# A change to a kernel

A Trainium2 kernel in raw Bass. Each change is traced through the code before it is run; then its result is given, and at the end why.

## The inputs

From the reference program:

~~~python
D_MODEL = 1024
BATCH = 1
SEQ = 256
DEPTH = 2
GRID_W = 64
CTX_LEN = 256
D_MIX = 1024
HEAD_DIM = 64
EPS = 1e-6
A_GROUPS = 4
A_WIDTH = A_GROUPS * HEAD_DIM
CHUNK = 128
B_HEADS = 8
B_KV_HEADS = 2
B_GROUP = B_HEADS // B_KV_HEADS
B_WIDTH = B_HEADS * HEAD_DIM
B_KV_WIDTH = B_KV_HEADS * HEAD_DIM
Q_BLOCK = 128
ATTN_SCALE = HEAD_DIM ** -0.5
ROPE_THETA = 10000.0
HALF_ROT = HEAD_DIM // 2
ROPE_FREQS = HALF_ROT // 2
C_HEADS = 4
C_WIDTH = C_HEADS * HEAD_DIM
M_CHUNK = 128
F_BIAS_LO = 3.0
F_BIAS_HI = 6.0
SPLIT_SIZES = (A_WIDTH, A_WIDTH, A_WIDTH,
               B_WIDTH, B_KV_WIDTH, B_KV_WIDTH, B_WIDTH,
               C_WIDTH, C_WIDTH, C_WIDTH, C_WIDTH, C_WIDTH, 4 * C_HEADS)
D_IN = 3 * A_WIDTH + 2 * B_WIDTH + 2 * B_KV_WIDTH + 5 * C_WIDTH + 4 * C_HEADS
N_MIXERS = 4
N_HEADS = D_MODEL // HEAD_DIM
RMS_EPS = 1e-6
NEG_INF = -1e30
ATTN_QBLOCK = 128
MOBA_BLOCK = 256
MOBA_TOPK = 3
MOBA_QCHUNK = 32
MLA_HEADS = N_HEADS
MLA_Q_LORA = 3 * D_MODEL // 8
def setup_inputs(seed=0):
    out = dict(first_inputs(seed))
    for name, value in second_inputs(seed + 1).items():
        if name != "x":
            out[name + "_2"] = value
    return out
def setup_inputs(seed=0):
    import zlib
    import numpy as np
    out = dict(_drawn_inputs(seed))
    spreads = {}
    factors = {'b_ada': 4.994,
     'g_norm': 6.622,
     'b_s': 8.0,
     'g_q': 8.0,
     'g_k': 8.0,
     'g_head': 8.0,
     'norm_mix_2': 5.507,
     'norm_final_2': 2.846,
     'b_q_norm_2': 8.0,
     'b_kv_norm_2': 8.0,
     'ffn_conv_b_2': 3.706}
    for name, (base, spread) in spreads.items():
        noise = np.random.default_rng([zlib.crc32(name.encode()), seed]).standard_normal(out[name].shape)
        drawn = base * np.exp(spread * noise) if base else spread * noise
        out[name] = jnp.asarray(drawn.astype(out[name].dtype))
    for name, factor in factors.items():
        out[name] = (out[name] * factor).astype(out[name].dtype)
    return out
~~~

## The kernel

This version passes the check below. Parts that the changes do not touch are left out, as marked.

~~~python
from contextlib import ExitStack
import numpy as np
import concourse.bass as bass
from concourse import mybir
F32 = mybir.dt.float32
F32R = mybir.dt.float32r
ALU = mybir.AluOpType
ACT = mybir.ActivationFunctionType
AXX = mybir.AxisListType.X
P = 128
D = 1024
KD = D // P
SEQ, CTX = 256, 256
# ... lines 14 to 28 left out
    at = 0
    for name, n in (("b_ada", 48), ("g_norm", 16), ("g_final", 8), ("norm_mix", 16), ("norm_ffn", 16),
                    ("norm_final", 8), ("q_norm", 3), ("kv_norm", 2), ("g_head", 4), ("conv_b", 44),
                    ("conv_w", 132), ("cond", 16), ("g_qk", 4)):
        VEC[name] = at
        at += n
    return at
NVEC = _vec_layout()
CON = {}
def _con_layout():
# ... lines 39 to 45 stand in the diff
    return at
NCON = _con_layout()
def shape_constants():
    c = np.zeros((P, NCON), np.float32)
    def put(name, a, rows=slice(0, P)):
        lo, hi = CON[name]
        c[rows, lo:hi] = a
    i, j = np.arange(P)[:, None], np.arange(P)[None, :]
    put("ident", (i == j))
    put("cond_rows", (i % 32 == j)[:, 0:2])
    put("blk", (i // 64 == j // 64))
    put("low", np.where(j <= i, 0, NEG))
    put("up", np.where(j >= i, 0, NEG))
    put("low01", j <= i)
    row = np.arange(P)
    gate_row, max_row = row % 64 < 16, (row % 64 >= 32) & (row % 64 < 48)
    used = (gate_row | max_row)[:, None]
    put("chunk_of", used & (row[:, None] % 16 // 4 == np.arange(4)))
    put("head_of", used & (row[:, None] % 4 == np.array(HEAD_ORDER)))
    put("row_gate", gate_row[:, None])
    put("row_one", max_row[:, None])
    put("row_sign", (gate_row.astype(np.float32) - max_row)[:, None])
    put("up01", j >= i)
    def rot(half):
# ... lines 70 to 76 stand in the diff
    put("duprot", np.concatenate([np.take(r16, 64 * kv + np.arange(P) % 64, axis=1) for kv in range(2)], 1))
    t = np.arange(SEQ)
    f16 = (np.float32(THETA) ** (-np.arange(16, dtype=np.float32) / 16)).astype(np.float32)
    d = np.arange(P) % 64
    pos = np.where(d[:, None] < 32, t[None] // GRID_W, t[None] % GRID_W).astype(np.float32)
    ang = pos * f16[d % 16][:, None]
    put("cos1", np.cos(ang))
    put("sin1", np.sin(ang))
# ... lines 85 to 91 stand in the diff
    put("sinm", np.sin(ang))
    return c
ADA, IN, OUT, QKV, WO_A, LAT, UQ, UKV, WO_B, FFN_ORDER = 12, 13, 4, 12, 4, 3, 3, 2, 4, 33
def ffn_order():
    order = [("gate", 0), ("up", 0)]
    for c in range(NF):
        if c + 1 < NF:
            order += [("gate", c + 1), ("up", c + 1)]
# ... lines 100 to 103 left out
IN_NAMES = (("ck", "bkv", "cv", "bq0", "bq1", "cq", "au", "av", "az", "bz0", "bz1", "cz", "co"),
# ... lines 105 to 122 left out
    def raises(self, key, by=1):
        sem = self.sem(key[0])
        self.value[key[0]] += by
        assert key not in self.reached, key
        self.reached[key] = self.value[key[0]]
        return sem, by
    def when(self, key):
        return self.sem(key[0]), 1 if self.known is None else self.known[key]
    def due(self, eng, *keys):
        points = []
        for key in keys:
            while not isinstance(key, list) and key in self.alias:
                key = self.alias[key]
            if isinstance(key, list):
                points += self.due(eng, *key)
            elif key is not None:
                sem, value = self.when(key)
                who = (str(eng.engine), key[0])
                if self.seen.get(who, 0) < value:
                    self.seen[who] = value
                    points.append((sem, value))
        return points
class Use:
    def __init__(self, mem, name, n, fill, free, before):
        self.mem, self.empty = mem, before
        kind = name.rstrip("0123456789")
        self.full = (f"{kind}_filled_by_{fill}", name, n)
        self.read = {who: (f"{kind}_read_by_{who}", name, n) for who in free}
        self.freed = list(self.read.values())
class Buffer:
    def __init__(self, name, mem):
        self.name, self.mem, self.n, self.before = name, mem, 0, []
    def take(self, fill, free):
        u = Use(self.mem, self.name, self.n, fill, free, self.before)
        self.n += 1
        self.before = u.freed
        return u
# ... lines 160 to 162 left out
    def take(self, fill, free=("dve",)):
        self.n += 1
        return self.buffers[(self.n - 1) % len(self.buffers)].take(fill, free)
# ... lines 166 to 171 left out
class Piece:
    pass
def program(nc, known, stream, vecs, con, x_in, gate_w, gate_b, b_s, w_s, last_gain, out):
    with ExitStack() as ctx:
        sg = Signals(nc, ctx, known)
        raises, when, due, alias = sg.raises, sg.when, sg.due, sg.alias
# ... lines 178 to 188 left out
        PROJ = sb("PROJ", [P, 21 * T])
# ... lines 190 to 222 left out
        def con_(name):
            return C[:, CON[name][0]:CON[name][1]]
# ... lines 225 to 230 left out
        def spread(ap, n, to):
            return ap.unsqueeze(2).broadcast_to([ap.shape[0], n, to])
        def factor(i):
            return flat(KDUP[:])[:, SEQ * i:SEQ * (i + 1)]
# ... lines 235 to 237 left out
        ident = con_("ident")
# ... lines 239 to 249 left out
        SPARE = Ring("spare", [PROJ[:, 6144 + 512 * i:6656 + 512 * i] for i in range(4)])
# ... lines 251 to 256 left out
        class Chunk:
            pass
        in_ring = []
        def take(n, split=True, at=None):
            got = []
            for j in range(n):
                c = Chunk()
                c.i = len(chunks)
                if at is None:
                    r = len(in_ring) % RAW
                    c.raw = raw[r]
                    c.loaded = (f"raw{r}_loaded", c.i)
                    c.before = in_ring[-RAW] if len(in_ring) >= RAW else None
                    in_ring.append(c)
                else:
                    c.raw = at[j]
                    c.loaded = (f"borrowed{c.i}_loaded", c.i)
                    c.before = None
                c.used = None
                c.split = split
                if split:
                    c.s = len(split_list)
                    c.w = (whi[c.s % SPLIT], wlo[c.s % SPLIT])
                    c.hi = [("weight_hi_made", c.s, h) for h in range(2)]
                    c.lo = [("weight_lo_made", c.s, h) for h in range(2)]
                    split_list.append(c)
                chunks.append(c)
                got.append(c)
            return got
# ... lines 286 to 316 left out
        def keep_clock(e, bank, n, *after):
            for point in due(e, ("ones_set",), *after):
                e.wait_ge(*point)
            for _ in range(n):
# ... lines 321 to 331 left out
        class AdaPair:
            def __init__(self, l, i, cs, room):
                self.l, self.i, self.cs, self.room = l, i, cs, room
                for c in cs:
                    c.used = ("ada_chunk_used", c.i)
            def take(self, ring, copied_by="dve"):
                self.row, self.turned = ring.take("pe", (copied_by,)), ring.take("pe", ("dve",))
            def multiply(self, e, n):
                c, row = self.cs[n], self.row
# ... lines 341 to 348 left out
            def copy_rows(self, e, who="dve"):
                for point in due(e, self.cs[0].used, self.cs[1].used):
                    e.wait_ge(*point)
                copy_out(who, self.room, self.row.mem[:]).then_inc(*raises(self.row.read[who]))
            def turn(self, e):
                for point in due(e, self.row.freed, self.turned.empty, ("ident_loaded",)):
                    e.wait_ge(*point)
                for j, src in enumerate((2, 3, 0, 1) if self.i < 4 else range(4)):
                    mm = nc.tensor.matmul(self.turned.mem[:, 2 * j:2 * j + 2], self.room[:, P * src:P * (src + 1)],
                                          con_("cond_rows"), start=True, stop=True, skip_group_check=True)
# ... lines 359 to 382 left out
        class AdaBeside:
# ... lines 384 to 386 left out
            def take_step(self, n):
                if n % 2 == 0 and n // 2 < len(self.pairs):
                    self.pairs[n // 2].take(self.ring)
            def split_first(self, e, who):
                pass
            def pe_step(self, e, n):
                if n % 2 == 0 and n > 0:
                    self.pairs[n // 2 - 1].turn(e)
                if n < 2 * len(self.pairs):
                    self.pairs[n // 2].multiply(e, n % 2)
            def step(self, e, who, n):
                if who == "dve":
                    if n % 2 == 0 and n > 0:
                        self.pairs[n // 2 - 1].add_bias(e)
                    if n % 2:
                        self.pairs[n // 2].copy_rows(e)
                split = split_hi if who == "act" else split_lo
                if n == self.steps - 2:
                    split(e, self.after.s + 0.5)
# ... lines 406 to 549 left out
        def norm(name, src, nk, n, width, ready, gain, shift=None, dst=0, op_free=None, in_place=False,
                 gain_ready=None):
# ... lines 552 to 715 left out
        def scaled_operand(name, src, nk, gain, ready, op_free, lo, dst=0, summed=None, gain_ready=None, given_by=None):
# ... lines 717 to 860 left out
        def fm_jobs(c, n, who, evict, first_token=0, order=range(KD)):
# ... lines 862 to 868 left out
        def tm_parts(c, lo, n, tts, at=0, first_token=0):
# ... lines 870 to 875 left out
        def copy_out(who, ins_out, ins_in, func=ACT.Copy, scale=1.0):
# ... lines 877 to 879 left out
        def projections(l, op_block, chunks_in):
            n = T if l == 0 else SEQ
            cs = dict(zip(IN_NAMES[l], chunks_in))
# ... lines 883 to 987 left out
        class HeadNorms:
# ... lines 989 to 1003 left out
            def scale(self, b):
                l, (at, m, g, ready), st = self.l, self.blocks[b], stage(f"qk{self.l}_scale")
                t, tot = self.t[b], self.ring.take("pe", ("act",))
                def pe(e):
                    for point in due(e, t.full, tot.empty, ("constants_loaded",)):
                        e.wait_ge(*point)
                    nc.tensor.matmul(tot.mem[:, 0:m], con_("blk"), t.mem[:, 0:m], start=True, stop=True).then_inc(
# ... lines 1011 to 1028 left out
            def rotate_keys(self):
# ... lines 1030 to 1033 left out
                def pe(e):
                    kn = proj(KB)[:, 0, :]
                    for kv in range(2):
# ... lines 1037 to 1039 left out
                        nc.tensor.matmul(turned[kv].mem[:, 0:SEQ], con_("duprot")[:, half], kn[:, 0:SEQ], start=True,
                                         stop=True).then_inc(*raises(turned[kv].full))
                        nc.tensor.matmul(plain[kv].mem[:], con_("dup")[:, half], kn, start=True, stop=True).then_inc(
                            *raises(plain[kv].full))
                def dve(e):
                    for kv in range(2):
                        tv = t.mem[:, SEQ * kv:SEQ * (kv + 1)]
                        for point in due(e, turned[kv].full):
                            e.wait_ge(*point)
                        nc.vector.tensor_tensor(tv, turned[kv].mem[:, 0:SEQ], con_("sin1"), ALU.mult).then_inc(
# ... lines 1050 to 1057 left out
                        nc.vector.tensor_tensor(KDUP[:, kv, 0:SEQ], KDUP[:, kv, 0:SEQ], tv, ALU.add).then_inc(
                            *(raises(t.read["dve"]) if kv else tick("dve")))
                st.pe, st.dve = pe, dve
            def rotate(self, b):
                l, (at, m, g, ready), st, t = self.l, self.blocks[b], stage(f"q{self.l}_rotate"), self.t[b]
                turned = self.ring.take("pe", ("dve",))
                x = proj(at)[:, 0, 0:SEQ]
                self.q_ready[b] = t.freed
                def pe(e):
                    for point in due(e, ("head_scaled", l, b), turned.empty):
                        e.wait_ge(*point)
                    nc.tensor.matmul(turned.mem[:, 0:SEQ], con_("rot16"), x, start=True, stop=True).then_inc(
                        *raises(turned.full))
                def dve(e):
                    for point in due(e, turned.full):
                        e.wait_ge(*point)
                    nc.vector.tensor_tensor(t.mem[:, 0:SEQ], turned.mem[:, 0:SEQ], con_("sin1"), ALU.mult).then_inc(
                        *raises(turned.read["dve"]))
                    nc.vector.tensor_tensor(x, x, con_("cos1"), ALU.mult).then_inc(*tick("dve"))
                    for point in due(e, turned.freed):
                        e.wait_ge(*point)
                    e.wait_ge(*ticked("dve"))
                    nc.vector.tensor_tensor(x, x, t.mem[:, 0:SEQ], ALU.add).then_inc(*raises(t.read["dve"]))
                st.pe, st.dve = pe, dve
        GAIN_ROW, ROWS = PROJ[:, 0:D], [PROJ[:, D + 512 * i:D + 512 * (i + 1)] for i in range(4)]
        MASK = [GWH[:, i].rearrange("p k n -> p (k n)") for i in range(2)]
        class CausalPairs:
# ... lines 1085 to 1089 left out
            def take_step(self, n):
                what, p = n
                if what == "score":
                    self.S[p] = [b.take("pe", ("act",)) for b in banks[2:4]]
                    self.E[p] = [b.take("act", ("pe",)) for b in tile.buffers[2 * (p % 4):2 * (p % 4) + 2]]
                    self.E[p][0].freed[:] = [self.E[p][1].read["pe"]]
                if what == "turn":
                    self.T[p] = [b.take("pe", (self.turned_by,)) for b in banks[4:6]]
                    self.full[p] = [(f"turned_by_{self.turned_by}", self.name, p)]
                    for r in range(2):
                        self.T[p][r].freed[:] = self.full[p]
                if what == "weigh":
                    self.O[p] = ORBANK.take("pe", ("act", "dve"))
            def block(self, k):
                return self.O[k].freed
            def pe_step(self, e, n):
# ... lines 1106 to 1145 left out
            def step(self, e, who, n):
                (self.act_step if who == "act" else self.dve_step)(e, *n)
# ... lines 1148 to 1196 left out
            def pool_step(self, e, n):
                what, p = n
                if what == "norm":
                    for point in due(e, ("sum_inverted", self.name, p)):
                        e.wait_ge(*point)
                    for r in range(2):
                        for b, (at, n) in enumerate(((0, P), (P, SEQ))):
                            x, i = self.E[p][r].mem[:, at:at + n], 2 * b + r
                            nc.gpsimd.tensor_tensor(x, x, STAT[:, p, 1, i:i + 1].broadcast_to([P, n]), ALU.mult).then_inc(
                                *raises(("p_normed", self.name, p, r) if b else ("p_part_normed", self.name, p, r)))
        class HeadPairs:
# ... lines 1208 to 1214 left out
            def take_step(self, j):
                if j < self.n:
                    self.S.append([r.take("pe", ("act",)) for r in self.rings])
                    self.E.append([tile.take("act", ("pe",)) for _ in range(2)])
                if self.lag <= j < self.n + self.lag:
                    i = j - self.lag
                    self.T.append([r.take("pe", (who,)) for r, who in zip(PAIR_TURNED, ("dve", "act"))])
                    self.O.append(self.last_outs.get(i, OPAIR).take("pe", ("dve",)))
                    e, t = self.E[i], self.T[i]
                    self.full.append([(f"turned_by_{who}", self.name, i) for who in ("dve", "act")])
                    e[0].freed[:] = [e[1].read["pe"]]
                    for r in range(2):
                        t[r].freed[:] = [self.full[i][r]]
# ... lines 1228 to 1238 left out
            def turn(self, e, j):
# ... lines 1240 to 1257 left out
            def pe_step(self, e, j):
                if j < self.n:
                    self.scores(e, j)
                if self.lag <= j < self.n + self.lag:
                    self.turn(e, j - self.lag)
# ... lines 1263 to 1294 left out
            def pool_step(self, e, j):
                n = self.blocks[j][3] * P
                for point in due(e, ("sum_inverted", self.name, j)):
                    e.wait_ge(*point)
                for r in range(2):
                    x = self.E[j][r].mem[:, 0:n]
                    nc.gpsimd.tensor_tensor(x, x, STAT[:, j % 8, 1, r:r + 1].broadcast_to([P, n]),
                                            ALU.mult).then_inc(*raises(("p_normed", self.name, j, r)))
# ... lines 1303 to 1314 left out
            def step(self, e, who, j):
                if who == "act":
                    if j < self.n:
                        self.exps(e, j)
                    if self.lag <= j < self.n + self.lag:
                        self.take_turned(e, "act", j - self.lag)
                    return
                if j < self.n:
                    self.maxima(e, j)
                if self.inverted < j <= self.n:
                    self.invert(e, j - 1)
                if self.lag <= j < self.n + self.lag:
                    self.take_turned(e, "dve", j - self.lag)
# ... lines 1328 to 1447 left out
        class Recurrent:
# ... lines 1449 to 1533 left out
            def running_maxima(self):
# ... lines 1535 to 1541 left out
                def dve(e):
# ... lines 1543 to 1557 left out
                    nc.vector.tensor_tensor(self.L.mem[:].rearrange("p (t s) -> p t s", s=P),
                                            self.S1.unsqueeze(1).broadcast_to([P, TT, P]),
                                            spread(con_("chunk_of"), TT, P), ALU.mult).then_inc(*raises(self.L.full))
# ... lines 1561 to 1605 left out
            def row_maxima(self):
# ... lines 1607 to 1614 left out
                def dve(e):
# ... lines 1616 to 1624 left out
                    nc.vector.tensor_tensor(self.Z.mem[:].rearrange("p (h t) -> p h t", t=P),
                                            self.S2.unsqueeze(1).broadcast_to([P, 4, P]),
                                            spread(con_("head_of"), 4, P), ALU.mult).then_inc(*raises(self.Z.full))
# ... lines 1628 to 1701 left out
            def begin(self, tt):
# ... lines 1703 to 1734 left out
                def dve(e):
                    for d, mask in ((0, "up"), (1, "low")):
                        for point in due(e, u.D[d].full, u.e[d].empty, ("constants_loaded",)):
                            e.wait_ge(*point)
                        nc.vector.tensor_tensor(u.e[d].mem[:].rearrange("p (h t) -> p h t", t=P),
                                                u.D[d].mem[:].rearrange("p (h t) -> p h t", t=P),
                                                con_(mask).unsqueeze(1).broadcast_to([P, 4, P]), ALU.add).then_inc(
# ... lines 1742 to 1762 left out
            def finish(self, tt):
                st, l, u = stage(f"chunk{self.l}_finish"), self.l, self.units[tt]
                A = [banks[2 + r].take("pe", ("dve",)) for r in range(2)]
# ... lines 1766 to 1773 left out
                def pe(e):
# ... lines 1775 to 1784 left out
                    mm.then_inc(*raises(A[1].full))
                def dve(e):
# ... lines 1787 to 1793 left out
                    for r in range(2):
                        w = weight(0, r).unsqueeze(3).broadcast_to([P, 2, 2, HD])
# ... lines 1796 to 1800 left out
                    for r in range(2):
                        nc.vector.tensor_tensor(DEN[:, r], DEN[:, r],
                                                v(A[r])[:, :, HD].rearrange("p (d j) -> p d j", j=2),
                                                ALU.add).then_inc(*tick("dve"))
                    for r in range(2):
                        nc.vector.tensor_tensor(X4[:, r], X4[:, r], v(A[r])[:, :, 0:HD], ALU.add).then_inc(
                            *raises(A[r].read["dve"]))
                    for point in due(e, A[1].freed):
# ... lines 1809 to 1824 left out
        class RecurrentOut:
# ... lines 1826 to 1832 left out
            def square(self):
                st, l, n, ng = stage(f"recurrent{self.l}_square"), self.l, self.n, self.ng
                self.sq = [large.take("act", ("dve",)) for _ in range(2)]
# ... lines 1836 to 1868 left out
            def turn(self):
                st, l = stage(f"recurrent{self.l}_turn"), self.l
                self.bank = [self.ring.take("pe", ("dve",)) for _ in range(2)]
# ... lines 1872 to 1912 left out
        def w_out_product(l, cs, op_block, gate):
            n = T if l == 0 else SEQ
            jobs = []
            for i, c in enumerate(cs):
# ... lines 1917 to 1929 left out
            s.limit = cs[-1].s + 3
            return s
        def added(name, cs, op_block, lo):
            jobs = []
            for i, c in enumerate(cs):
# ... lines 1935 to 1939 left out
            s.limit = cs[-1].s + 3
            return s
        class Parts:
            def __init__(self, product):
                self.product = product
            def take_step(self, n):
                pass
            def pe_step(self, e, n):
                i, ks = n
                if ks is not None:
                    self.product.fill_part(e, self.product.jobs[i], ks)
            def step(self, e, who, n):
                i, ks = n
                if ks is None:
                    self.product.empty_bank(e, who, self.product.jobs[i])
            def pool_step(self, e, n):
                pass
        class Jobs:
            def __init__(self, product, apart=False):
                self.product, self.apart = product, apart
            def take_step(self, n):
                pass
            def pe_step(self, e, n):
                what, i = n
                if what == "fill":
                    self.product.fill_bank(e, self.product.jobs[i])
                if what == "together":
                    for k in range(KD):
                        for j in i:
                            self.product.fill_part(e, self.product.jobs[j], (k,))
            def step(self, e, who, n):
                what, i = n
                if what == who:
                    self.product.empty_bank(e, who, self.product.jobs[i], ahead=who == "act" or not self.apart)
                if what == "low" and who == "dve":
                    self.product.split_next(e, who, self.product.jobs[i])
            def pool_step(self, e, n):
                pass
        def in_turn(s, plan, first):
            for what, n in plan:
                what.take_step(n)
            def pe(e):
                for what, n in plan:
                    what.pe_step(e, n)
            def act(e):
                first.split_first(e, "act")
                for what, n in plan:
                    what.step(e, "act", n)
            def dve(e):
                first.split_first(e, "dve")
                for what, n in plan:
                    what.step(e, "dve", n)
            def pool(e):
                for what, n in plan:
                    what.pool_step(e, n)
            s.pe, s.act, s.dve, s.pool = pe, act, dve, pool
        QKV_ORDER = ("q0", "k0", "v0", "q1", "k1", "q2", "k2", "q3", "k3", "v1", "v2", "v3")
        def moba_qkv(op_block, columns_ready, lo):
# ... lines 1998 to 2000 left out
            for name, c in zip(QKV_ORDER, take(QKV)):
                i = 4 * "qkv".index(name[0]) + int(name[1])
# ... lines 2003 to 2018 left out
            s.pair = [jobs[s.at[f"{c}{g}"]].u.freed for c in "qk" for g in range(4)]
            s.v_ready = [jobs[s.at[f"v{g}"]].u.freed for g in range(4)]
            s.qk, s.v = view, values
            return s
        def rotate(name, n_groups, group, nb, lhsT, cos, sin, ready, tables_ready=None):
            s = Piece()
            bank, t = {}, {}
            cs = [x.unsqueeze(1).broadcast_to([x.shape[0], nb, SEQ]) for x in (cos, sin)]
            s.ready = [[(f"{name}_rotated", i)] for i in range(n_groups)]
            def blocks_of(m):
                return m[:, 0:nb * SEQ].rearrange("p (a b) -> p a b", b=SEQ)
            def take_step(n):
                what, i = n
                if what == "turn":
                    bank[i] = ORBANK.take("pe", ("dve",))
                    t[i] = SPARE.take("dve", ("dve",))
                    alias[(f"{name}_rotated", i)] = t[i].read["dve"]
            def pe_step(e, n):
                what, i = n
                if what == "turn":
                    for point in due(e, ready(i), bank[i].empty):
                        e.wait_ge(*point)
                    nc.tensor.matmul(blocks_of(bank[i].mem), lhsT, group(i), start=True,
                                     stop=True).then_inc(*raises(bank[i].full))
            def step(e, who, n):
                what, i = n
                if who == "act":
                    return
                tv = blocks_of(t[i].mem)
                if what == "turn":
                    for point in due(e, bank[i].full, t[i].empty, tables_ready):
                        e.wait_ge(*point)
                    nc.vector.tensor_tensor(tv, blocks_of(bank[i].mem), cs[1], ALU.mult).then_inc(
                        *raises(bank[i].read["dve"]))
                else:
                    for point in due(e, bank[i].freed, (f"{name}_times_cos", i)):
                        e.wait_ge(*point)
                    nc.vector.tensor_tensor(group(i), group(i), tv, ALU.add).then_inc(*raises(t[i].read["dve"]))
            def pool_step(e, n):
                what, i = n
                if what == "turn":
                    for point in due(e, bank[i].full, tables_ready):
                        e.wait_ge(*point)
                    nc.gpsimd.tensor_tensor(group(i), group(i), cs[0], ALU.mult).then_inc(
                        *raises((f"{name}_times_cos", i)))
# ... lines 2064 to 2069 stand in the diff
                                     lo, summed=total, given_by=wo)
            op_block = operand.block
            r = factor(0)
            HH = [OPH[:, 2 * i:2 * i + 2, hidden:hidden + SEQ] for i in range(2)]
            HL = [OPL[:, 2 * i:2 * i + 2, hidden:hidden + SEQ] for i in range(2)]
            s = stage(f"ffn{l}")
            order = [(what, c, take(1)[0]) for what, c in ffn_order()]
            first = order[0][2]
            by = {(what, c): ch for what, c, ch in order}
# ... lines 2079 to 2091 left out
            rr = r.unsqueeze(1).broadcast_to([P, 2, SEQ])
# ... lines 2093 to 2262 left out
        def mla_q(which, factor_ready):
            jobs, at = [], sum(UQ_BLOCKS[:which.start])
            nbs = UQ_BLOCKS[which]
            for c, nb in zip(take(len(nbs)), nbs):
                for a in range(0, nb, 2):
# ... lines 2268 to 2271 left out
                    def evict(e, u, at=at, m=m):
                        for point in due(e, factor_ready):
                            e.wait_ge(*point)
                        nc.vector.scalar_tensor_tensor(
                            QN[:, at:at + m, :], u.mem[:, 0:m * SEQ].rearrange("p (a b) -> p a b", b=SEQ), 96 ** -0.5,
                            factor(3).unsqueeze(1).broadcast_to([P, m, SEQ]), ALU.mult,
# ... lines 2278 to 2281 left out
        def mla_k(factor_ready):
            c, = take(1)
            jobs = []
            for a in range(0, 8, 2):
                parts = [(c, lambda m, j=j: m[:, j * SEQ:(j + 1) * SEQ], 2,
                          lambda k, b=a + j: (cols(c, k, b * P, P, 1024), op(3 + k, 0, SEQ))) for j in range(2)]
                def evict(e, u, a=a):
                    for point in due(e, factor_ready):
                        e.wait_ge(*point)
                    rr = factor(2).unsqueeze(1).broadcast_to([P, 2, SEQ])
# ... lines 2292 to 2309 left out
        def mla_shared_key(ready, factor_ready):
            s = Piece()
# ... lines 2312 to 2314 left out
            def pe(e):
                for point in due(e, ready, bank.empty):
                    e.wait_ge(*point)
                nc.tensor.matmul(bank.mem[:, 0:SEQ], con_("rot16"), kr, start=True, stop=True).then_inc(
                    *raises(bank.full))
            def dve(e):
                for point in due(e, bank.full, t.empty):
                    e.wait_ge(*point)
                nc.vector.tensor_tensor(t.mem[:, 0:SEQ], bank.mem[:, 0:SEQ], con_("sinm"), ALU.mult).then_inc(
                    *raises(bank.read["dve"]))
            def pool(e):
                for point in due(e, bank.freed):
                    e.wait_ge(*point)
                nc.gpsimd.tensor_tensor(kr, kr, con_("cosm"), ALU.mult).then_inc(*tick("pool"))
# ... lines 2329 to 2332 left out
                nc.gpsimd.tensor_tensor(kr, kr, factor(0), ALU.mult).then_inc(*raises(("shared_key_given",)))
# ... lines 2334 to 2339 left out
        for i, at in enumerate(((None, area[0]), (area[1], area[2]), (area[3], area[4]), (None, None))):
# ... lines 2341 to 2346 left out
        for l in range(2):
# ... lines 2348 to 2398 left out
            else:
# ... lines 2400 to 2429 left out
                hn.rotate(0)
# ... lines 2431 to 2437 left out
            for tt in order:
# ... lines 2439 to 2441 left out
                if b:
                    hn.rotate(b - 1)
# ... lines 2444 to 2451 left out
            hn.rotate(3)
            mo = RecurrentOut(l, pr, rc.last)
            mo.square()
            if l == 0:
# ... lines 2456 to 2460 left out
                mo.turn()
# ... lines 2462 to 2469 left out
            else:
# ... lines 2471 to 2473 left out
                between = {0: lambda: (job("co_0"), gm.mix(), mo.turn(), mo.join_gates(), at.invert_first(), gm.gate()), 1: mo.gate,
                           4: lambda: weights_ahead(wo_chunks[0].s + 1)}
            kinds = ((0, 0, 4), (SEQ, 2, 2)) if l == 0 else ((0, 0, 4),)
            blocks = [(p, q0 + qt * P, kb0, nkb) for p in range(4) for q0, kb0, nkb in kinds for qt in range(2)]
# ... lines 2478 to 2481 left out
            y_keys = [[] for _ in range(8)]
# ... lines 2483 to 2518 left out
            for j, (p, *_) in enumerate(blocks):
# ... lines 2520 to 2527 left out
        def plain_norm(name, gains, k0, ready, op_free, in_place=False):
            return norm(name, x_block, KD, SEQ, D, ready, lambda v, k: vec(gains, k0 + k), op_free=op_free,
                        in_place=in_place)
        low, high = 0, SEQ
        class Extra:
            def __init__(self, pes, acts, dves, pools={}):
                self.pes, self.acts, self.dves, self.pools = pes, acts, dves, pools
            def take_step(self, n):
                pass
            def pe_step(self, e, n):
                if n in self.pes:
                    self.pes[n](e)
            def step(self, e, who, n):
                todo = self.acts if who == "act" else self.dves
                if n in todo:
                    todo[n](e)
            def pool_step(self, e, n):
                if n in self.pools:
                    self.pools[n](e)
# ... lines 2547 to 2605 left out
        def first_final_act(e):
            for i, name in enumerate(("ident", "low")):
                nc.scalar.activation(MASK[i], con_(name), ACT.Copy).then_inc(
# ... lines 2609 to 2611 left out
        def first_final_dve(e):
            pass
        normalised_stage("first_final", op0, first_final_act, first_final_dve, lambda e: (sum1.pool(e), sum2.pool(e)))
        qkv = moba_qkv(op0.block, [("moba_columns",)], high)
        alias[("moba_columns",)] = fbank.read["dve"]
        def mix0_act(e):
            inverse_root(e, "first_final", factor(0), sum1.tot.mem[:, 0:SEQ], 1.0 / D, sum1.full, sum1.tot.read["act"])
            inverse_root(e, "norm_mix0", factor(1), factor(1), 1.0 / D, sum2.tot.read["dve"], ("mix0_log",))
        def mix0_dve(e):
            r = factor(1)
            for point in due(e, ("factor_made", "first_final"), sum2.full):
                e.wait_ge(*point)
            nc.vector.tensor_tensor(r, factor(0), factor(0), ALU.mult).then_inc(*raises(("mix0_squared",)))
# ... lines 2625 to 2629 left out
            nc.vector.tensor_tensor(r, r, factor(0), ALU.mult).then_inc(*raises(("mix0_factor",)))
            e.wait_ge(*when(("mix0_factor",)))
            nc.vector.tensor_tensor(factor(2), con_("cos2"), factor(1), ALU.mult).then_inc(*raises(("moba_cos",)))
            nc.vector.tensor_tensor(factor(3), con_("sin2"), factor(1), ALU.mult).then_inc(*raises(("moba_sin",)))
        def x_normed(e):
            for k in range(KD):
                for point in due(e, op0.block(k), sum1.sq[k // 2].full, sum2.sq[k // 2].full, ("factor_made", "first_final")):
                    e.wait_ge(*point)
                x = x_block(k)
                nc.vector.scalar_tensor_tensor(x, x, vec("g_final", k), factor(0), ALU.mult,
                                               ALU.mult).then_inc(*raises(("x_normed", k)))
# ... lines 2641 to 2648 stand in the diff
                         lambda p: [rt.ready[p // 2], rt.ready[4 + p // 2]], lambda p: qkv.v_ready[p // 2],
                         "act", "dve", low)
        moba = stage("moba")
# ... lines 2652 to 2669 stand in the diff
                W(0, range(4, 5)), W(1, range(0, 2)), t_(7), w_(6), W(0, range(5, 6)), W(1, range(2, 4)), w_(7),
                W(0, range(6, 8)), W(0, None), W(1, range(4, 8)), W(1, None)]
        in_turn(moba, [item for items in plan for item in items], qkv)
        ff = ffn(0, wo, qkv.used, high, low)
        sumx = PairedSquares("norm_mix1", ("act", "dve"))
        op1 = scaled_operand("norm_mix1", x_block, KD, lambda k: vec("norm_mix", KD + k), ff.block, ff.operand_used,
                             high, summed=sumx, given_by=ff)
        normalised_stage("norm_mix1", op1, lambda e: None, lambda e: None, sumx.pool)
# ... lines 2678 to 2686 left out
        def mix1_act(e):
            inverse_root(e, "norm_mix1", factor(0), sumx.tot.mem[:, 0:SEQ], 1.0 / D, sumx.full, sumx.tot.read["act"])
        def mix1_dve(e):
            for point in due(e, sumx.tot.read["act"]):
                e.wait_ge(*point)
            nc.vector.tensor_scalar(factor(1), sumx.tot.mem[:, 0:SEQ], EPS / D, EPS * EPS, ALU.mult,
# ... lines 2693 to 2705 left out
        def latent_dve(total, out):
            def dve(e):
# ... lines 2708 to 2710 left out
                nc.vector.scalar_tensor_tensor(out, total.tot.mem[:, 0:SEQ], 1.0 / width, factor(1), ALU.mult,
# ... lines 2712 to 2718 left out
        mix1 = Extra({KVC: lambda e: turn_factor("mla", fbank2, factor(2), e, ("factor_made", "kv_norm")),
                      QF: lambda e: sumq.add(e, range(3)), KEY: key.pe, SX: sumx.add,
                      KVS: lambda e: sumkv.add(e, range(2))},
                     {X1: mix1_act, KVF: latent_act(sumkv, factor(2)), QF: latent_act(sumq, factor(3)),
                      A0: made[0][0], A1: made[1][0], A2: made[2][0]},
                     {X1: mix1_dve, KVF: latent_dve(sumkv, factor(2)),
                      KVC: lambda e: take_columns("mla", fbank2, 2, e), QF: latent_dve(sumq, factor(3)), KEY: key.dve,
# ... lines 2726 to 2741 left out
        rq = rotate("mla_rotate", 4, lambda i: QN[:, block_of[f"r{i}"]:block_of[f"r{i}"] + 1, :], 1, con_("rot16"),
                    con_("cosm"), con_("sinm"), lambda i: given[f"r{i}"])
        rows, few_rows = lambda r: slice(64 * r, 64 * r + 64), lambda p, r: slice(64 * (p % 2) + 32 * r,
                                                                                 64 * (p % 2) + 32 * r + 32)
        at = CausalPairs("mla", [lambda p, r: (QN[rows(r), block_of[f"n{p}"], :], KN[rows(r), p, :]),
                                 lambda p, r: (QN[few_rows(p, r), block_of[f"r{p // 2}"], :], lat(5)[few_rows(p, r)])],
                         lambda b, h: V3[:, b, h * HD:(h + 1) * HD],
                         lambda p: [given[f"n{p}"], rq.ready[p // 2], mk[p // 2].u.freed, ("shared_key_given",)],
                         lambda p: [mv[2 * (p // 4) + t].u.freed for t in range(2)], "dve", "pe", high)
# ... lines 2751 to 2754 left out
        L, (J, K, V_) = (lambda i: full(Jobs(la), i)), (
            lambda i, name=name: full(Jobs(mj, True), MLA_ORDER.index(f"{name}{i}")) for name in "QKV")
        Ra, Rb = (lambda i, what=what: [(rq, (what, i))] for what in ("turn", "add"))
        M = lambda i: [(mix1, i)]
        Z = lambda name: [(Jobs(mj, True), ("low", MLA_ORDER.index(name)))]
        sc, mx, ex, n_, tu, tk, we, ou = (lambda p, what=what: [(at, (what, p))] for what in (
            "score", "max", "exp", "norm", "turn", "turned", "weigh", "out"))
        W = lambda i, ks: [(beside, (i, ks))]
        plan = [[(Jobs(la), ("together", (0, 1)))], M(SX), L(0)[1:], M(A0), L(1)[1:], M(A1), M(X1), L(2)[:1], M(KVS), M(KVF), L(2)[1:], M(A2), K(0), M(KVC), M(QF), M(KEY), J(0), Ra(0), K(1),
                Rb(0), J(1),
                sc(0), mx(0), ex(0), K(2), Ra(1), K(3), Rb(1), n_(0), J(2), Z("K3"),
                sc(1), mx(1), ex(1), J(3), n_(1), Z("Q2"),
                sc(2), mx(2), ex(2), tu(0), tk(0), Ra(2), V_(0), n_(2), Rb(2), V_(1),
                sc(3), mx(3), ex(3), tu(1), tk(1), J(4), n_(3), we(0), ou(0), V_(2),
                sc(4), mx(4), ex(4), tu(2), tk(2), J(5), Z("Q5"), n_(4), we(1), ou(1), Ra(3), V_(3),
                sc(5), mx(5), Rb(3), ex(5), tu(3), tk(3), J(6), Z("V3"), n_(5), we(2), ou(2),
                sc(6), mx(6), ex(6), tu(4), tk(4), W(0, range(0, 2)), n_(6), Z("Q6"), we(3), ou(3), W(0, range(2, 3)),
                sc(7), mx(7), ex(7), tu(5), tk(5), W(1, range(0, 2)), n_(7), we(4), ou(4), W(0, range(3, 4)),
# ... lines 2773 to 2775 left out
        plan = [item for items in plan for item in items]
        in_turn(mla, plan, la)
# ... lines 2778 to 2782 left out
        def _(sp):
# ... lines 2784 to 2816 left out
        def _(pe):
# ... lines 2818 to 2821 left out
        def _(act):
# ... lines 2823 to 2826 left out
        def _(dve):
# ... lines 2828 to 2831 left out
        def _(pool):
# ... lines 2833 to 2845 left out
def lay_out(i):
# ... lines 2847 to 2866 left out
    qkv = a["a_w_qkv_2"][0]
    n = QKV // 3
    qkv_order = [n * "qkv".index(name[0]) + int(name[1]) for name in
                 ("q0", "k0", "v0", "q1", "k1", "q2", "k2", "q3", "k3", "v1", "v2", "v3")]
    s += [blocks(qkv, 256)[qkv_order], blocks(a["a_w_o_2"][0], 256)]
# ... lines 2872 to 2874 left out
        return np.stack([part[what][c] for what, c in ffn_order()])
# ... lines 2876 to 2900 left out
    return {
# ... lines 2902 to 2906 left out
        "gate_b": np.broadcast_to(a["b_gates"][None], (P, 2, 16)),
        "b_s": np.broadcast_to(b_s, (2, 2, 2, HD, P)).reshape(2, 2, P, P).transpose(2, 0, 1, 3),
        "w_s": a["w_s"].transpose(0, 3, 1, 2),
        "last_gain": np.broadcast_to(a["norm_final_2"], (P, D)),
# ... lines 2911 to 2920 left out
~~~

## The check

Each version is built for the chip and then run in the instruction-level simulator with its race detector on. The run must end, and the outputs must be finite and agree with the reference within bounds. A version can fail by a data race, a semaphore race, a deadlock, NaN or inf, wrong values, a read of memory that it has not written, or a refusal by the build. The simulator fills memory that was never written with NaN and refuses most reads of bytes that still belong to an earlier tile. The race detector takes semaphore waits and drains, with what follows from them, as order. Queue order serves between TensorE's matmuls and transposes, except in the row-tile case below; on another engine it does not order a compute instruction's write after an earlier compute instruction's read, whatever the distance. It also counts as data races, when nothing orders them, two engines on one PSUM bank and 32-partition quadrant, reads included; two matmuls from different row tiles of one tiling mode into one bank and quadrant; and two Pool instructions in which different Q7 cores both read or both write the same 16 partitions, the cores being counted from each operand's start partition. A wait on an engine's compute instruction covers its earlier compute instructions. Most reads of SBUF or PSUM bytes last written under another tensor's name are refused, padding included.

## Change 1, to the kernel above

~~~diff
--- before.py
+++ after.py
@@ -39,7 +39,7 @@
     at = 0
     for name, n in (("ident", 128), ("cond_rows", 2), ("blk", 128), ("low", 128), ("up", 128), ("low01", 128), ("up01", 128), ("chunk_of", 4), ("head_of", 4),
                     ("row_gate", 1), ("row_one", 1), ("row_sign", 1),
-                    ("rot16", 128), ("rot32", 128), ("dup", 256), ("duprot", 256),
+                    ("rot16", 128), ("dup", 256), ("duprot", 256),
                     ("cos1", 256), ("sin1", 256), ("cos2", 256), ("sin2", 256), ("cosm", 256), ("sinm", 256)):
         CON[name] = (at, at + n)
         at += n
@@ -70,7 +70,6 @@
         first = (j % (2 * half)) < half
         return np.where(first & (i == j + half), -1.0, 0.0) + np.where(~first & (i == j - half), 1.0, 0.0)
     put("rot16", rot(16))
-    put("rot32", rot(32))
     dup = [(i == 64 * kv + j % 64).astype(np.float32) for kv in range(2)]
     put("dup", np.concatenate(dup, 1))
     r16 = rot(16).astype(np.float32)
@@ -85,7 +84,7 @@
     inv = (np.float32(THETA) ** (-np.arange(0, 64, 2, dtype=np.float32) / 64)).astype(np.float32)
     ang = t[None].astype(np.float32) * inv[np.arange(P) % 32][:, None]
     put("cos2", np.cos(ang))
-    put("sin2", np.sin(ang))
+    put("sin2", np.where(d[:, None] < 32, -1.0, 1.0) * np.sin(ang))
     inv = (np.float32(THETA) ** (-np.arange(0, 32, 2, dtype=np.float32) / 32)).astype(np.float32)
     ang = t[None].astype(np.float32) * inv[np.arange(P) % 16][:, None]
     put("cosm", np.cos(ang))
@@ -2064,6 +2063,48 @@
             s.pool_step = pool_step
             s.take_step, s.pe_step, s.step = take_step, pe_step, step
             return s
+        def swap_by_dma(name, n_groups, group, cos, sin, ready, tables_ready):
+            s = Piece()
+            t = {i: SPARE.take("dma", ("dve",)) for g in range(n_groups // 2) for i in (g, g + n_groups // 2)}
+            cs = [x.unsqueeze(1).broadcast_to([P, 2, SEQ]) for x in (cos, sin)]
+            s.ready = [t[i].freed for i in range(n_groups)]
+            def swapped(i):
+                return [(f"{name}{i}_swapped", h) for h in range(4)]
+            def blocks_of(m):
+                return m.rearrange("p (a b) -> p a b", b=SEQ)
+            def take_step(n):
+                pass
+            def pe_step(e, n):
+                pass
+            def step(e, who, n):
+                what, i = n
+                if what == "swap" and who == "act":
+                    for point in due(e, ready(i), t[i].empty):
+                        e.wait_ge(*point)
+                    for h in range(4):
+                        e.dma_start(blocks_of(t[i].mem)[32 * h:32 * h + 32], group(i)[32 * (h ^ 1):32 * (h ^ 1) + 32]).then_inc(
+                            *raises(swapped(i)[h], 16))
+                if who == "act":
+                    return
+                tv = blocks_of(t[i].mem)
+                if what == "turn":
+                    for point in due(e, swapped(i)[3], tables_ready):
+                        e.wait_ge(*point)
+                    nc.vector.tensor_tensor(tv, tv, cs[1], ALU.mult).then_inc(*raises((f"{name}_times_sin", i)))
+                if what == "add":
+                    for point in due(e, (f"{name}_times_sin", i), (f"{name}_times_cos", i)):
+                        e.wait_ge(*point)
+                    nc.vector.tensor_tensor(group(i), group(i), tv, ALU.add).then_inc(*raises(t[i].read["dve"]))
+            def pool_step(e, n):
+                what, i = n
+                if what == "turn":
+                    for point in due(e, swapped(i)[3], tables_ready):
+                        e.wait_ge(*point)
+                    nc.gpsimd.tensor_tensor(group(i), group(i), cs[0], ALU.mult).then_inc(
+                        *raises((f"{name}_times_cos", i)))
+            s.pool_step = pool_step
+            s.take_step, s.pe_step, s.step = take_step, pe_step, step
+            return s
         def ffn(l, wo, op_free, lo, hidden):
             total = PairedSquares(f"ffn{l}")
             operand = scaled_operand(f"ffn{l}", x_block, KD, lambda k: vec("norm_ffn", KD * l + k), wo.block, op_free,
@@ -2641,8 +2682,8 @@
         mix0 = Extra({0: lambda e: (sum1.add(e), sum2.add(e)),
                       1: lambda e: turn_factor("moba", fbank, factor(1), e, ("mix0_factor",))},
                      {0: mix0_act}, {0: mix0_dve, 1: lambda e: take_columns("moba", fbank, 0, e), 2: x_normed})
-        rt = rotate("moba_rotate", 8, lambda i: qkv.qk[:, 2 * i:2 * i + 2, :], 2, con_("rot32"), factor(2), factor(3),
-                    lambda i: qkv.pair[i], [("moba_cos",), ("moba_sin",)])
+        rt = swap_by_dma("moba", 8, lambda i: qkv.qk[:, 2 * i:2 * i + 2, :], factor(2), factor(3),
+                         lambda i: qkv.pair[i], [("moba_cos",), ("moba_sin",)])
         rows = lambda r: slice(64 * r, 64 * r + 64)
         at = CausalPairs("moba", [lambda p, r: (qkv.qk[rows(r), p, :], qkv.qk[rows(r), 8 + p, :])],
                          lambda b, h: qkv.v[:, b, h * HD:(h + 1) * HD],
@@ -2652,18 +2693,18 @@
         wo = added("moba_out", take(WO_A), at.block, low)
         wo.begun, beside, qkv_jobs = 2, Parts(wo), Jobs(qkv)
         F, A, V_ = (lambda name, what=what: [(qkv_jobs, (what, qkv.at[name]))] for what in ("fill", "act", "dve"))
-        Ra, Rb = (lambda i, what=what: [(rt, (what, i))] for what in ("turn", "add"))
+        Rs, Ra, Rb = (lambda i, what=what: [(rt, (what, i))] for what in ("swap", "turn", "add"))
         s_, n_, t_, w_ = (lambda p, names=names: [(at, (what, p)) for what in names] for names in
                           (("score", "max", "exp"), ("norm",), ("turn", "turned"), ("weigh", "out")))
         W = lambda i, ks: [(beside, (i, ks))]
-        plan = [[(qkv_jobs, ("together", (qkv.at["q0"], qkv.at["k0"])))], A("q0"), V_("q0"), A("k0"), V_("k0"),
+        plan = [[(qkv_jobs, ("together", (qkv.at["q0"], qkv.at["k0"])))], A("q0"), Rs(0), V_("q0"), A("k0"), Rs(4), V_("k0"),
                 [(mix0, 0)], F("v0"), [(mix0, 1)], A("v0"), Ra(0), Ra(4), Rb(0), Rb(4), V_("v0"), [(mix0, 2)],
-                F("q1"), A("q1"), s_(0), V_("q1"), n_(0),
-                F("k1"), A("k1"), s_(1), V_("k1"), n_(1),
-                F("q2"), A("q2"), Ra(1), Ra(5), t_(0), Rb(1), Rb(5), V_("q2"),
-                F("k2"), w_(0), A("k2"), s_(2), t_(1), V_("k2"), n_(2),
-                F("q3"), w_(1), A("q3"), s_(3), Ra(2), Ra(6), Rb(2), Rb(6), V_("q3"), t_(2), n_(3),
-                F("k3"), A("k3"), s_(4), t_(3), V_("k3"), n_(4),
+                F("q1"), A("q1"), Rs(1), s_(0), V_("q1"), n_(0),
+                F("k1"), A("k1"), Rs(5), s_(1), V_("k1"), n_(1),
+                F("q2"), A("q2"), Rs(2), Ra(1), Ra(5), t_(0), Rb(1), Rb(5), V_("q2"),
+                F("k2"), w_(0), A("k2"), Rs(6), s_(2), t_(1), V_("k2"), n_(2),
+                F("q3"), w_(1), A("q3"), Rs(3), s_(3), Ra(2), Ra(6), Rb(2), Rb(6), V_("q3"), t_(2), n_(3),
+                F("k3"), A("k3"), Rs(7), s_(4), t_(3), V_("k3"), n_(4),
                 F("v1"), A("v1"), s_(5), Ra(3), Ra(7), t_(4), Rb(3), Rb(7), V_("v1"), n_(5),
                 F("v2"), w_(2), w_(3), A("v2"), s_(6), t_(5), V_("v2"), n_(6),
                 F("v3"), w_(4), A("v3"), s_(7), V_("v3"), n_(7), W(0, range(0, 4)), t_(6), w_(5),
~~~

### Trace

1. The hunks in order.
   - `_con_layout`: `rot32` (128 columns) goes, so `NCON` falls by 128 and later offsets shift.
   - `shape_constants`: `put("rot32", ...)` goes.
   - `sin2` gains a sign: -1 for `d < 32`, +1 otherwise.
   - New `swap_by_dma`: eight SPARE uses, 32 DMAs issued by ACT, eight semaphores `moba0_swapped` to `moba7_swapped`, in-place DVE and Pool multiplies, and a DVE add.
   - `rt` now comes from it. ORBANK loses eight takes and PE loses eight matmuls.
   - `plan`: `Rs(0)` to `Rs(7)` are placed after the matching `A(...)`.

2. Constants. `con_` reads `CON[name]`, and both layout and `put` use the same dictionary, so the shift is consistent. The only printed reader of `rot32` was the removed `rotate` call. MLA uses `con_("rot16")`, which stays. `d = np.arange(P) % 64` is defined before the `sin2` line, and `d[:, None]` broadcasts from [128,1] to [128,256]. Closed.

3. Is the arithmetic the same? The old matmul gave out[j] = sum over i of rot32[i,j]·x[i]. For j%64 < 32 that is -x[j+32], otherwise x[j-32]. The DMA for h=0 writes rows 0:32 from `32 * (0 ^ 1)` = 32:64. h=1 takes 0:32, h=2 takes 96:128, and h=3 takes 64:96. The sign sits in `sin2`, which `factor(3) = con_("sin2") * factor(1)` carries. Row 5 gets -sin·x[37], and row 70 (d=6) gets -sin·x[102]. Both equal the old value. The printed readers of `sin2` end at `factor(3)`. Closed.

4. DMA semaphore counts. For i=0, `raises(swapped(i)[h], 16)` sets targets 16, 32, 48, 64 on one semaphore. Could an intermediate value mislead a wait, given that four DMAs in flight share it? The Trainium skill's DMA page warns that a partial count does not tell which transfer landed. The only waits are on `swapped(i)[3]`, which is 64. That is the total of all increments the semaphore ever gets, so it requires all four full completions. Keys are distinct for each i and h, so `assert key not in self.reached` holds. Closed.

5. Source bytes of the DMA. `qkv.pair[i]` is `jobs[...].u.freed` for q0..q3, k0..k3, so i=0 and i=4 match q0 and k0. ACT runs `due(e, ready(i), t[i].empty)` before the four DMAs. Even if the eviction ran on ACT, an explicit semaphore wait is formed. The old PE turn waited on the same keys to read the same bytes.

6. In-place update of the source. Pool writes `group(i)` after waiting for 64, so all four DMA reads have ended. DVE adds into `group(i)` after waiting for `times_cos` and for its own `times_sin`. Both waits are explicit, so DVE's read-after-write on `tv` is covered by a semaphore. DVE's in-place `tv` multiply also waits for 64. Pool and DVE touch different tiles during "turn". `due` also waits on `moba_cos` and `moba_sin` for the factors. Closed.

7. SPARE slots. `t` takes in the order 0,4,1,5,2,6,3,7, the order in which `Ra` took them before. With four slots a,b,c,d: 0→a, 4→b, 1→c, 5→d, 2→a, 6→b, 3→c, 7→d. `Rs(2)` waits for `t[0].freed`, raised by `Rb(0)`, the last reader of slot a. `Rs(3)` waits for `Rb(1)` and `Rs(7)` for `Rb(5)`. Can an older tile still be live in slot a when `Rs(0)` writes, now earlier than before? `t[0].empty` holds the freed keys of the previous ring user. If that user is a square tile read by `sum1.add` on PE, ACT waits for PE step `(mix0, 0)`. It follows only `together(q0,k0)`, whose fills do not need ACT's `A("k0")` for their own weights as far as the print shows. Use of columns 6144:8192 outside the ring is in lines left out. The q0 product depends on the whole preceding layer's output, which narrows that risk.

8. Deadlock, first trips. ACT: `A("q0")`, `Rs(0)`, `A("k0")`, `Rs(4)`. If DVE evicts q0, ACT waits for `V_("q0")`, DVE's first printed plan item. Its bank comes from PE, and any next high half it needs comes from `A("q0")`, already issued. The same holds for k0. DVE reaches `Ra(0)` after mix0, by which time the swaps are issued.

9. Deadlock, q1 and k1. `Rs(1)` precedes ACT's exp(0). DVE does max(0) and then `V_("q1")`. Does max(0) need exp(0)? The order score, max, exp has exp following max, and score(0) needs rotations 0 and 4, which are done. So ACT's wait ends. In k1, score(1) needs banks freed by exp(0), which ACT issued before `A("k1")`. Closed.

10. Deadlock, q2 and k2. DVE runs `Ra(1)`, `Ra(5)`, `Rb(1)`, `Rb(5)`, `V_("q2")` while ACT may wait in `Rs(2)`. Swaps 1 and 5 were issued earlier. Pool must first pass `n_(0)` and `n_(1)`, which follow DVE inversions fed by exp(0) and exp(1), also before `Rs(2)`. In k2, score(2) needs exp(1), and weigh(0) needs turned(0), which ACT did in the q2 group. `Rs(6)` therefore ends.

11. Deadlock, last trips. In q3, before `V_("q3")`, DVE needs out(1), max(3) and the adds of 2 and 6. turned(1) and exp(2) are in ACT's k2 group, `Rs(2)` and `Rs(6)` are issued, and Pool's norm(2) follows DVE's `n_(2)`. In k3, score(4) needs exp(3) and rotations 2 and 6, all ahead of `Rs(7)`. `Ra(3)` and `Ra(7)` come in the v1 group, after `Rs(7)`. No cycle appears.

12. Readers of the result. `s.ready = [t[i].freed ...]` is the key raised by the add, and `rt.ready[p // 2], rt.ready[4 + p // 2]` index 0..7. `due` accepts nested lists. Nothing waits on the dma `full` key of these uses, so no unreached key arises. ORBANK's removed uses drop their take, full and read together, so no wait on them is orphaned.

13. Legality. ACT may issue a plain DMA. Destination and source are [32,2,256] with partitions in dim 0, starting at multiples of 32. Source and destination partitions differ but come from dim 0 alone. A cast would be refused on this path, since the Trainium skill allows it only from GpSimd and counts any float32r destination as one. The dtype of `PROJ` is declared through `sb`, whose default is left out. The size of `view` and the total number of semaphores are also left out, and eight are added. The Pool multiply of `group(i)` reads two SBUF operands with equal partitions, as before.

14. Weighing. No printed line yields a fault. The riskiest new access is ACT's DMA into a SPARE slot and out of `group(i)`, followed by Pool's overwrite. `due(e, ready(i), t[i].empty)` and the wait on `swapped(i)[3]` at 64 close it. The remaining doubt is a build refusal from an unseen dtype or the semaphore budget, or an unseen user of that PROJ region. The forecast is a pass.

Verdict before the run: it passes the check (chance of passing: 77 in 100).

### Result

The version passed the check. It also gave the right result on a Trainium2 chip.

## Why change 1 passed

A near version deadlocked:

~~~text
DeadlockException: Deadlock detected!
simulate(): machine quiescent with 9 timeline(s) still parked — deadlock:
  Core 0: ACT waits for DVE, DVE waits for ACT.
  Core 0: ACT is stuck at I-9532 (DMACopy, kernel.py:2085): spare_read_by_dve (Sem165) is 0 and must be >= 1. DVE I-11788 (TensorTensor, kernel.py:2097) would add 1, but comes 11 instructions after I-11769, where DVE is stuck; 11 more instructions would add to it.
  Core 0: DVE is stuck at I-11769 (EventSemaphore, just before kernel.py:2665): factor_made (Sem171) is 0 and must be >= 1. ACT I-9539 (Activation, kernel.py:714) would add 1, but comes 5 instructions after I-9532, where ACT is stuck; 6 more instructions would add to it.
[cut]
~~~

From that version to this one:

~~~diff
--- before.py
+++ after.py
@@ -2066,5 +2066,5 @@
         def swap_by_dma(name, n_groups, group, cos, sin, ready, tables_ready):
             s = Piece()
-            t = [SPARE.take("dma", ("dve",)) for _ in range(n_groups)]
+            t = {i: SPARE.take("dma", ("dve",)) for g in range(n_groups // 2) for i in (g, g + n_groups // 2)}
             cs = [x.unsqueeze(1).broadcast_to([P, 2, SEQ]) for x in (cos, sin)]
             s.ready = [t[i].freed for i in range(n_groups)]
~~~

The version could most easily have broken at `Rs(4)`. ACT issues it in the plan before `(mix0, 0)`, and it waits for `t[4].empty`.

The near version took the SPARE tiles in the order 0 to 7. With four slots, use 4 reused the slot of use 0, so its `empty` was `t[0].freed`, raised by the DVE add in `Rb(0)`. DVE reaches that add only after `mix0_dve`, which waits for `("factor_made", "first_final")`. ACT raises that in `mix0_act`, behind `Rs(4)`. The message shows both halves: ACT at the DMACopy with `spare_read_by_dve` 0 of 1, and DVE at `factor_made` 0 of 1.

Here `for i in (g, g + n_groups // 2)` takes 0, 4, 1, 5, 2, 6, 3, 7. Swap 4 has its own slot. The first reuse is swap 2 after `Rb(0)`, then 6 after `Rb(4)`, 3 after `Rb(1)` and 7 after `Rb(5)`. Each add stands in the plan before its `Rs` and needs nothing from ACT behind it.

The rule comes from the code: `Ring.take` hands out slots in call order, and a queue blocked on a slot must not hold the work that frees it. The DMA page's rule is met too: each `swapped(i)` semaphore is awaited only at its full 64.

The trace in hindsight. Step 7 decided it, with the slot list 0→a, 4→b, 1→c, 5→d, and steps 8 to 11 carried the waits of the swaps through the plan. Step 8 did not set `Rs(4)` against the `factor_made` wait in `mix0_dve`, the very cycle of the near version; the slot list of step 7 closes that cycle all the same.

Step 13 is false: "eight are added". `moba_times_sin` is new as well, so nine are added; `moba_times_cos` only replaces `moba_rotate_times_cos`.

Step 7 guessed at an earlier square tile in SPARE. The message's count of 1 means no earlier use was read by DVE. Steps 7 and 13 rested on left-out lines; the pass settles dtype, semaphore budget and the PROJ region for the checker, and the right chip result supports it.

To carry over. When ring tiles are taken ahead of a plan and the fill moves to an earlier point on an in-order queue, list the slots in the order of the fills and check that the read freeing each slot does not depend on work behind the waiting fill on that queue.
